# A change to a kernel

A Trainium2 kernel in Tile. Each change is traced through the code before it is run; then its result is given, and at the end why.

## The inputs

From the reference program:

~~~python
D_MODEL = 1024
BATCH = 1
SEQ = 1024
DEPTH = 1
D_PLE = 256
D_FF = 2816
NH_M = 4
DV_M = D_MODEL // 8
DK_M = DV_M // 2
CHUNK_M = 64
CONV_W = 4
NH_F = 8
DH_F = D_MODEL // 16
Q_BLOCK = 128
D_MIX = NH_M * DV_M + NH_F * DH_F
IN_SIZES = (2 * NH_M * DK_M, NH_M * DV_M, NH_M * DV_M, 2 * NH_M,
            NH_F * DH_F, NH_F * DH_F, NH_F * DH_F, NH_F)
N_IN = sum(IN_SIZES)
EPS = 1e-6
MLSTM_F_BIAS = 3.0
FOX_F_BIAS = 2.0
kernel_name = "hymba_mlstm_fox_macaron"
_drawn_inputs = setup_inputs
def setup_inputs(seed: int = 0) -> dict:
    key = jax.random.key(seed)
    ks = jax.random.split(key, 24)
    f32 = jnp.float32
    def nrm(k, shape, fan_in):
        return jax.random.normal(k, shape, f32) * fan_in ** -0.5
    def gain(k, n):
        return 1.0 + 0.02 * jax.random.normal(k, (DEPTH, n), f32)
    b_gates = jnp.concatenate(
        [0.1 * jax.random.normal(ks[9], (DEPTH, NH_M), f32),
         MLSTM_F_BIAS + 0.1 * jax.random.normal(ks[10], (DEPTH, NH_M), f32)], axis=-1)
    return {
        "x": jax.random.normal(ks[0], (BATCH, SEQ, D_MODEL), f32),
        "p": jax.random.normal(ks[1], (DEPTH, BATCH, SEQ, D_PLE), f32),
        "ffn1_norm": gain(ks[2], D_MODEL),
        "ffn1_w_gate": nrm(ks[3], (DEPTH, D_MODEL, D_FF), D_MODEL),
        "ffn1_w_up": nrm(ks[4], (DEPTH, D_MODEL, D_FF), D_MODEL),
        "ffn1_w_down": nrm(ks[5], (DEPTH, D_FF, D_MODEL), D_FF),
        "mix_norm": gain(ks[6], D_MODEL),
        "w_in": nrm(ks[7], (DEPTH, D_MODEL, N_IN), D_MODEL),
        "conv_qk": nrm(ks[8], (DEPTH, CONV_W, 2 * NH_M * DK_M), CONV_W),
        "b_mlstm_gates": b_gates,
        "b_fox_f": FOX_F_BIAS + 0.1 * jax.random.normal(ks[11], (DEPTH, NH_F), f32),
        "mlstm_out_norm": gain(ks[12], NH_M * DV_M),
        "fox_out_norm": gain(ks[13], NH_F * DH_F),
        "w_out": nrm(ks[14], (DEPTH, D_MIX, D_MODEL), D_MIX),
        "ffn2_norm": gain(ks[15], D_MODEL),
        "ffn2_w_gate": nrm(ks[16], (DEPTH, D_MODEL, D_FF), D_MODEL),
        "ffn2_w_up": nrm(ks[17], (DEPTH, D_MODEL, D_FF), D_MODEL),
        "ffn2_w_down": nrm(ks[18], (DEPTH, D_FF, D_MODEL), D_FF),
        "ple_gate_norm": gain(ks[19], D_MODEL),
        "w_ple_gate": nrm(ks[20], (DEPTH, D_MODEL, D_MODEL), D_MODEL),
        "w_ple_proj": nrm(ks[21], (DEPTH, D_PLE, D_MODEL), D_PLE),
        "ple_proj_norm": gain(ks[22], D_MODEL),
        "final_norm": 1.0 + 0.02 * jax.random.normal(ks[23], (D_MODEL,), f32),
    }
def setup_inputs(seed=0):
    import zlib
    import numpy as np
    out = dict(_drawn_inputs(seed))
    spreads = {}
    factors = {'ffn1_norm': 5.541,
     'mix_norm': 2.888,
     'mlstm_out_norm': 58.832,
     'fox_out_norm': 35.842,
     'ffn2_norm': 8.0,
     'ple_gate_norm': 64.0,
     'ple_proj_norm': 60.92,
     'final_norm': 8.47}
    for name, (base, spread) in spreads.items():
        noise = np.random.default_rng([zlib.crc32(name.encode()), seed]).standard_normal(out[name].shape)
        drawn = base * np.exp(spread * noise) if base else spread * noise
        out[name] = __import__('jax').numpy.asarray(drawn.astype(out[name].dtype))
    for name, factor in factors.items():
        out[name] = (out[name] * factor).astype(out[name].dtype)
    return out
~~~

## The kernel

This version passes the check below. Parts that the changes do not touch are left out, as marked.

~~~python
import itertools
from contextlib import ExitStack
import concourse.bass as bass
import concourse.tile as tile
from concourse import mybir
from concourse._compat import with_exitstack
from concourse.masks import make_identity
F32 = mybir.dt.float32
F32R = mybir.dt.float32r
AF = mybir.ActivationFunctionType
ALU = mybir.AluOpType
AX = mybir.AxisListType
PSUM = bass.MemoryType.PSUM
P = 128
S = 1024
# ... lines 16 to 23 left out
class Net:
    def __init__(self, ctx, tc):
# ... lines 26 to 31 left out
        self.rp = pool("rp", bufs=4)
        self.wp = pool("wp", bufs=4)
        self.xp = pool("xp", bufs=4)
# ... lines 35 to 42 left out
        self.tD = self.dp.tile([P, 3, 4, 512], F32, tag="tD", name="tD")
# ... lines 44 to 49 left out
        r = self.rp.tile([P, KT, P], F32, tag="raw", name="raw")
# ... lines 51 to 53 left out
        r = self.rp.tile([P, D], F32, tag="raw", name="raw")
        self.nc.sync.dma_start(out=r, in_=w[r0:r0 + P, :])
        return r
    def split(self, raw, pool=None, tag="w", aside=False, bufs=None):
        pool = pool or self.wp
        shape = list(raw.shape)
        hi, lo = (pool.tile(shape, F32R, tag=tag + n, name=tag + n, **({"bufs": bufs} if bufs else {})) for n in ("hi", "lo"))
        self.split_from(hi, lo, raw, aside)
        return hi, lo
    def split2(self, raw, aside=False):
        return [self.split(raw[:, 4 * j:4 * j + 4, :], aside=aside) for j in range(2)]
    def row_bcast(self, row, name):
        t = self.rp.tile([P, row.shape[-1]], F32, tag="raw", name=name)
        self.nc.sync.dma_start(out=t, in_=row.partition_broadcast(P))
        return t
    def acc(self, name="acc"):
        return self.ps.tile([P, 512], F32, tag="acc", name=name, bufs=1)
# ... lines 71 to 80 left out
    def split_from(self, hi, lo, src, aside=False):
        self.nc.scalar.copy(out=hi, in_=src)
# ... lines 83 to 95 left out
        return tuple(self.xp.tile([P, 4, 512], F32R, tag=t, name=t) for t in ("xhi", "xlo"))
    def new_xt(self):
        return [[self.xunit() for _ in range(2)] for _ in range(2)]
    def normer(self, src, gain, dst):
        nc = self.nc
        queue = []
        def rows(i):
            xn = self.rp.tile([P, D], F32, tag="raw", name="xn")
            self.norm_rows(src(i), gain, xn)
            queue.append((i, xn))
        def transposes():
            i, xn = queue.pop(0)
            for b, (hi, lo) in enumerate(dst(i)):
                pt = self.tr()
                for j in range(4):
                    k = 4 * b + j
                    nc.tensor.transpose(pt[:, j, :], xn[:, k * P:(k + 1) * P], self.ident)
                self.split_from(hi, lo, pt)
        def step(i):
            rows(i)
            if i:
                transposes()
        step.rows, step.next = rows, transposes
        return step
    def into(self, xt):
        def dst(i):
            c = (i % 4) * P
            return [[t[:, :, c:c + P] for t in u] for u in xt[i // 4]]
        return dst
    def turned(self, B, rows):
        if "ps" in B:
            pt = B["ps"].tile([P, 512], F32, tag="pp", name="pt", bufs=5).rearrange("p (a b) -> p a b", a=4)
        else:
            pt = self.tr()
        for j in range(4):
            self.nc.tensor.transpose(pt[:, j, :], rows[:, j * P:(j + 1) * P], self.ident)
        return pt
    def wino_normer(self, src, gain, B, rows, bufs):
        nc = self.nc
        queue, kept = [], []
        def step(i):
            if i < bufs[1]:
                xn = rows.tile([P, D], F32, tag="xk", name="xn", bufs=bufs[1])
                kept.append(xn)
            else:
                xn = rows.tile([P, D], F32, tag="xn", name="xn", bufs=bufs[0])
            self.norm_rows(src(i), gain[0], xn)
            o = None
            if i >= 4 and i - 4 < bufs[1]:
                o = kept.pop(0)
            elif i >= 4:
                o = self.rp.tile([P, D], F32, tag="raw", name="xo")
                nc.sync.dma_start(out=o, in_=self.xnD[:, i - 4, :])
            queue.append((i, xn, o))
            if i:
                finish()
        def finish():
            i, xn, o = queue.pop(0)
            c = (i % 4) * P
            put = lambda name, src: self.split_from(B[name][0][:, :, c:c + P], B[name][1][:, :, c:c + P], src)
            quad = lambda t, b: t[:, b * 512:b * 512 + 512].rearrange("p (a c) -> p a c", a=4)
            pa = self.turned(B, xn[:, 0:512])
            pb = self.turned(B, xn[:, 512:1024])
            a, b = quad(xn, 0), quad(xn, 1)
            if i < 4:
                put("B11", pa)
                put("B21", pb)
                nc.scalar.copy(out=a, in_=pa)
                nc.scalar.copy(out=b, in_=pb)
                if i >= bufs[1]:
                    nc.sync.dma_start(out=self.xnD[:, i, :], in_=xn)
                return
            oa, ob = quad(o, 0), quad(o, 1)
            sub = lambda d, x, y, e=nc.vector: e.tensor_tensor(out=d, in0=x, in1=y, op=ALU.subtract)
            sub(a, pa, oa)
            put("B22", pb)
            sub(b, pb, a)
            put("T1", a)
# ... lines 174 to 180 stand in the diff
        hi, lo = B[name]
        for k in range(4):
            self.nc.scalar.copy(out=hi[:, k, :], in_=lo[:, k, :].bitcast(F32))
# ... lines 184 to 190 stand in the diff
            def blk(t, k):
                if t not in st:
                    st[t] = self.raw_cols(w, (m + (t == "b")) * P)
                return st[t][:, 4 * k:4 * k + 4, :]
            def comb(name, x, y, op):
                st[name] = pools["tmp"].tile([P, 4, P], F32, tag="S", name=name, bufs=3)
                nc.vector.tensor_tensor(out=st[name], in0=x(), in1=y(), op=op)
                return st[name]
            a0 = "a0" if m == 0 else "a"
            A11, A12, A21, A22 = (lambda: blk("a", 0)), (lambda: blk("a", 1)), (lambda: blk("b", 0)), (lambda: blk("b", 1))
            S1 = lambda: comb("S1", A21, A22, ALU.add)
            S3 = lambda: comb("S3", A11, A21, ALU.subtract)
            def S2():
                return st["S2"] if "S2" in st else comb("S2", lambda: st["S1"], A11, ALU.subtract)
            def S4():
                S2()
                return comb("S4", A12, lambda: st["S2"], ALU.subtract)
            t2k = lambda name, tag, bufs=2: pools["tmp"].tile([P, 512], F32, tag=tag, name=name, bufs=bufs)
            add = lambda d, x, y: nc.vector.tensor_tensor(out=d, in0=x, in1=y, op=ALU.add)
            def slot(r, c):
                if which == 1:
                    return t2k("t", "u" if c else "t")
                if c not in s:
                    s[c] = pools["tmp"].tile([P, 2, 512], F32, tag="s", name="s")
                s[r, c] = s[c][:, r, :]
                return s[r, c]
            def out(r, c, x, y, t):
                if y is not None:
                    add(t, x, y)
                    x = t
                if which == 0:
                    nc.scalar.activation(out=t, in_=x, func=AF.Silu)
                    return
                nc.vector.tensor_tensor(out=t, in0=x, in1=s[r, c], op=ALU.mult)
                st["H", r, c] = t
                hidden(r, c)
            def hidden(r, c):
                def put(j, x):
                    nc.sync.dma_start(out=self.hidD[:, ORDER.index(j), m // 2, :], in_=x)
                def sub(d, x, y):
                    nc.vector.tensor_tensor(out=d, in0=x, in1=y, op=ALU.subtract)
                t = st["H", r, c]
                if (r, c) == (1, 0):
                    put(2, t)
                    x = pools["x"].tile([P, 512], F32, tag="x", name="x")
                    sub(x, t, st["H", 0, 0])
                    put(3, x)
                    return
                if r == c:
                    put(1 + 3 * r, t)
                if ("H", 0, 1) in st and ("H", 1, 1) in st:
                    x = pools["x"].tile([P, 512], F32, tag="x", name="x")
                    h0, h1, h2 = st["H", 0, 0], st["H", 0, 1], st["H", 1, 1]
                    sub(x, h0, h1)
                    put(7, x)
                    add(h1, h1, h2)
                    put(5, h1)
                    sub(h0, h1, h0)
                    put(6, h0)
            def block01():
                if "C" in st and "U2" in st:
                    out(0, 1, st["C"], st["U2"], st["U2"])
            def after(n, acc):
                if n == 1:
                    st["u"] = t2k("p1", "p1", 1)
                    nc.scalar.copy(out=st["u"], in_=acc)
                elif n == 2:
                    out(0, 0, acc, st["u"], slot(0, 0))
                elif n == 5:
                    st["t5"] = slot(1, 1)
                    nc.scalar.copy(out=st["t5"], in_=acc)
                elif n == 3:
                    st["C"] = acc
                    block01()
                elif n == 6:
                    st["U2"] = slot(0, 1)
                    nc.scalar.copy(out=st["U2"], in_=acc)
                    block01()
                elif n == 7:
                    out(1, 1, acc, st["t5"], st["t5"])
                else:
                    out(1, 0, acc, None, slot(1, 0))
            def op(n, left, right):
                def prep():
                    if right in ("T2", "T3", "T4"):
                        st[n] = self.split(left(), pools["x"], "v", bufs=2)
                    else:
                        st[n] = self.split(left())
                def run():
                    bank = {6: 1, 7: 1, 4: 1, 3: 5}.get(n, n)
                    if bank == n:
                        st["acc", n] = pools["ps"].tile([P, 512], F32, tag="pp", name="pp", bufs=5)
                    acc = st["acc", bank]
                    (ah, al), (bh, bl) = st[n], B[right]
                    for k in range(4):
# ... lines 286 to 291 stand in the diff
            s = {}
            both = pair(m, 0, s), pair(m, 1, s)
            if m == 0:
                ops += [x[n] for n in (1, 2, 5, 3, 6, 7, 4) for x in both]
            else:
                ops += [x[n] for x in both for n in (1, 5, 6, 2, 7, 3, 4)]
        early, ahead = 4, 2
        done = ran = 0
        def prep(n):
            nonlocal done
            while done < min(n, len(ops)):
                ops[done][0]()
                done += 1
        def products(hi=len(ops)):
            nonlocal ran
            while ran < hi:
                if ran >= early:
                    prep(ran + 1 + ahead)
# ... lines 310 to 316 stand in the diff
        W = {}
        def weights(name, tiles):
            c, n = int(name[0]) - 1, int(name[1]) - 1
            W[name] = [tiles[q // 4][:, q % 4, :] for q in range(NQ)]
            for b, t in enumerate(tiles):
                q, e = 4 * b, min(4 * b + 4, NQ)
                nc.sync.dma_start(out=t[:, :e - q, :], in_=wv[c][:, q:e, n * 512:n * 512 + 512])
                yield
        xs = [t.bitcast(F32) for _ in range(3) for t in self.xunit()]
        run_all(weights("11", xs[:3]))
        sh, sl = self.xunit()
        units = [(j, q) for j in ORDER + (8,) for q in range(NQ)]
        raws, ops, p, T4 = {}, {}, {}, {}
        def quarter(c, dt=F32R):
            return p["dn"].tile([P, 4, 512], dt, tag=f"w{c}", name="w", bufs=3 + c)
        def fetch(j, q):
            e = min(q + 2, NQ)
            if j in (4, 8):
                t = p["dn"].tile([P, 2, 256], F32, tag="ar", name="ar", bufs=2)
                nc.sync.dma_start(out=t[:, :e - q, :], in_=self.hidD[:, 6, q:e, (j == 8) * 256:(j == 8) * 256 + 256])
                raws[j, q], raws[j, q + 1] = t[:, :e - q, :], None
            else:
                t = self.rp.tile([P, 2, 512], F32, tag="raw", name="ar")
                nc.sync.dma_start(out=t[:, :e - q, :], in_=self.hidD[:, ORDER.index(j), q:e, :])
                for x in range(q, e):
                    raws[j, x] = t[:, x - q, :]
        def prep(n):
            j, q = units[n]
            for u in units[n:n + 3]:
                if u not in raws:
                    fetch(*u)
            raw = raws.pop((j, q))
            w = lambda name: W[name][q]
            sub = lambda d, x, y: nc.vector.tensor_tensor(out=w(d), in0=w(x), in1=w(y), op=ALU.subtract)
            if j in (4, 8):
                if raw is not None:
                    e = raw.shape[1]
                    p["a"] = [p["dn"].tile([P, 2, 256], F32R, tag=t, name=t, bufs=2) for t in ("ah", "al")]
                    self.split_from(*(t[:, :e, :] for t in p["a"]), raw)
                if j == 4:
                    if q % 4 == 0:
                        p["t4"] = [quarter(c) for c in (0, 1)]
                    T4[q] = [t[:, q % 4, :] for t in p["t4"]]
                    self.split_from(T4[q][0], T4[q][1], W["22"][q])
                ops[n] = [t[:, q % 2, :] for t in p["a"]], T4[q]
                return
            if j == 5:
                sub("11", "12", "11")
            elif j == 6:
                sub("11", "22", "11")
            a = self.split(raw.rearrange("p (a c) -> p a c", a=4))
            a = [t.rearrange("p a c -> p (a c)") for t in a]
            b = sh[:, n % 4, :], sl[:, n % 4, :]
            self.split_from(b[0], b[1], w({1: "11", 2: "21", 5: "11", 3: "22", 6: "11", 7: "12"}[j]))
            if j == 3:
                sub("12", "22", "12")
            elif j == 6:
                sub("22", "21", "11")
            ops[n] = a, b
        yield
        done = 2
        for n in range(done):
            prep(n)
        yield
        with tc.tile_pool(reuse_waits="tile", name="dn", bufs=1, side="right") as dn, \
# ... lines 382 to 390 left out
            def evict(j, i):
                a = acc[i]
                if j == 1:
                    nc.scalar.copy(out=u[i], in_=a)
                    return lambda: upd(i, 0, u[i])
                elif j in (2, 3):
                    upd(i, j == 3, a)
                elif j == 5:
                    upd(4 + i, 1, a)
                    upd(i, 1, a)
                elif j == 6:
                    nc.vector.tensor_tensor(out=u[i], in0=a, in1=u[i], op=ALU.add)
                    return lambda: upd(i, 1, u[i])
                elif j == 7:
# ... lines 405 to 408 left out
            for n, (j, q) in enumerate(units):
                while done < min(n + 3, len(units)):
                    prep(done)
# ... lines 412 to 414 left out
                (ah, al), (bh, bl) = ops.pop(n)
                tiles = {4: (0, 1), 8: (2, 3)}.get(j, range(4))
                rest = []
                for x, i in enumerate(tiles):
# ... lines 419 to 422 left out
                    if q == NQ - 1:
                        rest.append(evict(j, i))
# ... lines 425 to 429 left out
    def ffn(self, h, gain, w_gate, w_up, w_down, norms, hook, bufs, rest, early=False, release=None, home=None):
        back = home or (lambda i: self.hD[:, i, :])
        B = {n: self.xunit() for n in ("B11", "B21", "B22", "T1")}
        pools = {}
        prepare, products = self.swiglu(B, w_gate, w_up, pools)
        with ExitStack() as ctx:
# ... lines 436 to 439 left out
            with ExitStack() as rows:
                h[NT - 2:] = self.residual(rows)
                g = []
                load_gain = lambda: g.append(self.row_bcast(gain, "gain"))
                step = self.wino_normer(lambda i: h[i], g, B, pool("nr", rows, bufs=1, side="right"), bufs)
                if early:
                    working()
                norms(step, prepare, products, pools, load_gain)
                if not early:
                    working()
                    products(2)
                step.last()
                products(4)
                prepare(8)
                if home is None:
                    for i in (NT - 2, NT - 1):
                        self.nc.sync.dma_start(out=back(i), in_=h[i])
            if release:
                release()
            pools["x"] = xb = pool("xb", bufs=1, side="right")
            for n in ("T2", "T3", "T4"):
                B[n] = tuple(xb.tile([P, 4, 512], F32R, tag=n + t, name=n + t) for t in ("hi", "lo"))
                self.nc.sync.dma_start(out=B[n][1].bitcast(F32), in_=self.tD[:, int(n[1]) - 2, :, :])
            for n, name in enumerate(("T2", "T3", "T4")):
                products(6 + n)
                self.wino_rest(B, name)
            down = self.down(h, w_down, hook)
            products(products.total - 6)
            next(down)
            products(products.total - 2)
            next(down)
            products()
        h[NT - 2:] = self.residual(rest)
        for i in (NT - 2, NT - 1):
            self.nc.sync.dma_start(out=h[i], in_=back(i))
        run_all(down)
    def ple_rows(self, p, w_proj, ps):
        nc = self.nc
        with self.tc.tile_pool(reuse_waits="tile", name="pe", bufs=1, side="right") as pe:
            def rows(i):
                pt = self.tr()
                for k in range(2):
                    nc.tensor.transpose(pt[:, k, :], pr[i][:, k * P:(k + 1) * P], self.ident)
                ph, pl = (pe.tile([P, 2, P], F32R, tag=n, name=n, bufs=2) for n in ("ph", "pl"))
                self.split_from(ph, pl, pt[:, 0:2])
                return ph, pl
            pv = p.rearrange("(i p) d -> p i d", p=P)
            pr, raw = {}, []
            def load_p(lo, hi):
                t = self.rp.tile([P, hi - lo, DPLE], F32, tag="raw", name="pr")
                nc.sync.dma_start(out=t, in_=pv[:, lo:hi, :])
                for i in range(lo, hi):
                    pr[i] = t[:, i - lo, :]
            load_p(0, 1)
            raw.append(self.raw_rows(w_proj, 0))
            yield
            raw.append(self.raw_rows(w_proj, P))
            nxt = rows(0)
            w = [self.split(raw[0], pe, "wp0")]
            yield
            load_p(1, 4)
            w.append(self.split(raw[1], pe, "wp1"))
            yield
            load_p(4, 8)
            yield
            for i in range(NT):
                ph, pl = nxt
                if i + 1 < NT:
                    nxt = rows(i + 1)
                o = self.rp.tile([P, D], F32, tag="raw", name="pp")
                for nh in range(2):
                    cs = slice(nh * 512, nh * 512 + 512)
                    acc = ps.tile([P, 512], F32, tag="pp", name="pp", bufs=5)
                    for k in range(2):
                        self.mm3(acc, ph[:, k, :], pl[:, k, :], w[k][0][:, cs], w[k][1][:, cs], k == 0, k == 1)
                    nc.scalar.copy(out=o[:, cs], in_=acc)
                    if nh == 1:
                        nc.sync.dma_start(out=self.ppD[:, i, :], in_=o)
                    yield
def weave(main, fill, frac):
    a = b = 0.0
    live = True
    for cost in main:
        if cost is None:
            b += next(fill, 0.0) or 0.0
            continue
        a += cost
        while live and b < frac * a:
            cost = next(fill, -1)
            if cost is None:
                break
            live = cost != -1
            b += cost
    for cost in fill:
        assert cost is not None
def proj_stream(N, w, xt, jobs, bank=None, begun=None, aside=False):
    def get(j):
        c = jobs[j][0]
        return N.split2(N.raw_cols(w, c) if isinstance(c, int) else c(), aside)
    nxt = begun or get(0)
    for j, (_, sink, ready) in enumerate(jobs):
        cur = nxt
        while ready is not None and not ready():
            yield None
        if begun and j == 0:
            sink(0, None)
            if len(jobs) > 1:
                nxt = get(1)
        for half in range(1 if begun and j == 0 else 0, 2):
            acc = bank() if bank else N.acc("pj")
            for k in range(KT):
                (hi, lo), (xh, xl), j4 = cur[k // 4], xt[half][k // 4], k % 4
                N.mm3(acc, hi[:, j4, :], lo[:, j4, :], xh[:, j4, :], xl[:, j4, :], k == 0, k == KT - 1)
                yield 0.65
            if half == 0 and j + 1 < len(jobs):
                nxt = get(j + 1)
            sink(half, acc)
def run_all(gen):
    for _ in gen:
        pass
C_MQK, C_MV, C_MO, C_MIF, C_FQ, C_FK, C_FV, C_FF = 0, 512, 1024, 1536, 1544, 2056, 2568, 3080
NCH = 8
BIG = -(2.0 ** 100)
class Mix:
    def __init__(self, N, a):
        self.N, self.tc, self.nc = N, N.tc, N.nc
        self.a = a
        self.w = a["w_in"][0]
    def consts(self, pool):
        nc, N = self.nc, self.N
        self.ident_r = pool.tile([P, P], F32R, tag="ident_r", name="ident_r")
        nc.vector.tensor_copy(out=self.ident_r, in_=N.ident)
        m = N.rp.tile([P, P], F32, tag="raw", name="mask")
        nc.vector.memset(m, 0.0)
        nc.gpsimd.affine_select(out=m, in_=m, pattern=[[-1, P]], compare_op=ALU.is_ge, fill=BIG, base=0,
                                channel_multiplier=1)
        self.mask_r = pool.tile([P, P], F32R, tag="mask_r", name="mask_r")
        nc.vector.tensor_copy(out=self.mask_r, in_=m)
        rows = N.rp.tile([24, P], F32, tag="raw", name="prow")
        nc.sync.dma_start(out=rows[0:16, :], in_=self.a["conv_qk"][0].rearrange("j (c p) -> (j c) p", p=P))
        nc.sync.dma_start(out=rows[16:20, :], in_=self.a["mlstm_out_norm"][0].rearrange("(c p) -> c p", p=P))
        nc.sync.dma_start(out=rows[20:24, :], in_=self.a["fox_out_norm"][0].rearrange("(c p) -> c p", p=P))
# ... lines 582 to 585 left out
    def begin(self, xt):
# ... lines 587 to 589 left out
        for j, w in enumerate(self.begun):
# ... lines 591 to 595 left out
            o = N.rp.tile([P, 512], F32, tag="raw", name="begun")
            nc.scalar.copy(out=o, in_=acc)
# ... lines 598 to 600 left out
        raw = N.rp.tile([P, KT, P], F32, tag="raw", name="raw_g")
# ... lines 602 to 607 left out
    def gates(self, xt, keep, gp, bank):
# ... lines 609 to 634 left out
        B = t("A")
# ... lines 636 to 641 left out
        nc.scalar.copy(out=lf0[z], in_=lf[32:36])
        nc.scalar.copy(out=b0[z], in_=B[32:36])
# ... lines 644 to 667 left out
        nc.scalar.copy(out=X[z], in_=e[z])
# ... lines 669 to 691 left out
        ch, cl, nh, nl = (t(n, F32R) for n in ("T1", "T2", "T3", "lf"))
# ... lines 693 to 695 left out
        nc.vector.tensor_scalar(out=nh[f], in0=ch[f].bitcast(F32), scalar1=-1.0, scalar2=None, op0=ALU.mult)
        nc.vector.tensor_scalar(out=nl[f], in0=cl[f].bitcast(F32), scalar1=-1.0, scalar2=None, op0=ALU.mult)
        for j, src in enumerate((ch, cl, nh, nl)):
# ... lines 699 to 711 left out
    def mlstm(self, xt, keep):
        nc, N = self.nc, self.N
        with ExitStack() as ctx:
# ... lines 715 to 724 left out
            def qk_sink(ct):
                def sink(half, acc):
# ... lines 727 to 733 left out
                    else:
                        nc.scalar.copy(out=zh, in_=acc)
# ... lines 736 to 745 left out
            def v_sink(hd):
                def sink(half, acc):
                    vt = mt.tile([P, 512], F32, tag="vt", name="vt")
                    nc.scalar.copy(out=vt, in_=acc)
                    turned.append((vt, half, hd))
# ... lines 751 to 757 left out
            def o_sink(hd):
                def sink(half, acc):
                    nc.scalar.copy(out=G1[:, hd, half * 512:half * 512 + 512], in_=acc)
                    if half == 1 and hd % 2 == 1:
                        nc.scalar.activation(out=G1[:, hd - 1:hd + 1, :], in_=G1[:, hd - 1:hd + 1, :], func=AF.Sigmoid)
                        opened.append(hd // 2)
# ... lines 764 to 879 left out
    def put_y(self, pool, k, half, src, gain=None, bufs=2, tags=("yhi", "ylo")):
# ... lines 881 to 887 left out
        cs = slice(half * 512, half * 512 + 512)
        nc.sync.dma_start(out=N.yD[:, k, 0, cs], in_=hi.bitcast(F32))
        nc.sync.dma_start(out=N.yD[:, k, 1, cs], in_=lo.bitcast(F32))
    def fox(self, xt, xw):
        nc, N = self.nc, self.N
        mm = nc.tensor.matmul
        with self.tc.tile_pool(reuse_waits="tile", name="xk", bufs=1) as xk, self.tc.tile_pool(reuse_waits="tile", name="xt", bufs=2) as xq, \
# ... lines 895 to 897 left out
            for s in range(NSET):
# ... lines 899 to 901 left out
                sets.append((q1, k1, q2, k2))
            V = {}
            def q_sink(p):
                def sink(half, acc):
                    cs = slice(half * 512, half * 512 + 512)
                    for a in range(2):
# ... lines 908 to 912 left out
                        nc.scalar.mul(out=q1[src, cs], in_=acc[src], mul=0.125)
                        nc.vector.scalar_tensor_tensor(out=q1[lo, cs], in0=acc[src], scalar=0.125,
                                                       in1=q1[src, cs].bitcast(F32), op0=ALU.mult, op1=ALU.subtract)
# ... lines 916 to 918 left out
            def k_sink(p):
                def sink(half, acc):
                    cs = slice(half * 512, half * 512 + 512)
                    for a in range(2):
# ... lines 923 to 927 left out
                        nc.scalar.copy(out=k1[src, cs], in_=acc[src])
                        if half == 1:
                            nc.sync.dma_start(out=k1[lo, :].bitcast(F32), in_=k1[src, :].bitcast(F32))
                        nc.vector.tensor_tensor(out=k2[0:64, cs], in0=acc[src], in1=k1[src, cs].bitcast(F32), op=ALU.subtract)
# ... lines 932 to 934 left out
            def v_sink(p):
                def sink(half, acc):
# ... lines 937 to 939 left out
                    nc.scalar.copy(out=vt, in_=acc)
                    later(1, lambda: back(vt, half))
                def back(vt, half):
# ... lines 943 to 947 left out
                    nc.scalar.copy(out=vv[:, :, 0:4:3, :], in_=pv)
# ... lines 949 to 955 left out
            def scores(hd, qb):
# ... lines 957 to 959 left out
                for i in (2 * qb, 2 * qb + 1):
# ... lines 961 to 965 left out
                    for s, (s0, s1) in enumerate(segs):
                        ps = xps.tile([P, 512], F32, tag="S", name="sc", bufs=3)[:, 0:s1 - s0]
# ... lines 968 to 973 left out
                        sc.append(ps)
# ... lines 975 to 983 left out
                    pm.append(pr)
                    yield 0.1 + 2 * n * 0.00043
                return pm
            def values(hd, qb, pm):
                p, a = divmod(hd, 2)
                ot = xps.tile([P, 256], F32, tag="ot", name="ot")
                def products(jj, th, tl):
# ... lines 991 to 998 left out
                    if last:
                        cs = slice(qb * 256, qb * 256 + 256)
                        hi, lo = slice(64 * a, 64 * a + 64), slice(64 - 64 * a, 128 - 64 * a)
                        tmp = xq.tile([P, 256], F32, tag="tmp", name="tmp", bufs=1)
                        nc.scalar.copy(out=tmp[hi], in_=ot[lo])
                        nc.vector.tensor_tensor(out=O[p][hi, cs], in0=ot[hi], in1=tmp[hi], op=ALU.add)
# ... lines 1005 to 1008 left out
                for jj in range(qb + 1):
# ... lines 1010 to 1022 left out
                    later(3, lambda jj=jj, th=th, tl=tl: products(jj, th, tl))
                    yield 0.45 + tick()
            steps, queue = [0], []
            def later(n, fn):
                queue.append((steps[0] + n, fn))
# ... lines 1028 to 1080 left out
            bank = lambda: xps.tile([P, 512], F32, tag="S", name="pj", bufs=3)
            run_all(proj_stream(N, self.w, xt, jobs(0), bank))
            self.wf = []
            def weights():
                k = len(self.wf)
                if k < 4 and done["head"] >= 6 + k // 2:
# ... lines 1087 to 1089 left out
                    self.wf.append(w)
            banks = itertools.cycle((lambda: xps.tile([P, 512], F32, tag="acc", name="acc"), N.acc))
# ... lines 1092 to 1099 left out
    def out_m(self, between, bank):
# ... lines 1101 to 1103 left out
        for half in range(2):
            cs = slice(half * 512, half * 512 + 512)
            for part in range(2):
                nc.sync.dma_start(out=y[half][part].bitcast(F32), in_=N.yD[:, 0:4, part, cs])
        for k in range(4):
            raw = N.raw_rows(self.a["w_out"][0], k * P)
            for nh in range(2):
                N.split_from(w[nh][0][:, k, :], w[nh][1][:, k, :], raw[:, nh * 512:nh * 512 + 512], True)
        for i in range(NT):
            hr = N.rp.tile([P, D], F32, tag="raw", name="hr")
# ... lines 1114 to 1116 left out
            for nh in range(2):
                cs = slice(nh * 512, nh * 512 + 512)
                acc = bank()
                for k in range(4):
                    N.mm3(acc, yh[:, k, ts], yl[:, k, ts], w[nh][0][:, k, :], w[nh][1][:, k, :], k == 0, k == 3)
                    yield 1.05
                nc.vector.tensor_tensor(out=hr[:, cs], in0=acc, in1=hr[:, cs], op=ALU.add)
            nc.sync.dma_start(out=N.hD[:, i, :], in_=hr)
            between()
    def out_f(self, h, after):
        nc, N = self.nc, self.N
        with self.tc.tile_pool(reuse_waits="tile", name="wo", bufs=1) as wo, self.tc.tile_pool(reuse_waits="tile", name="wops", bufs=1, space=PSUM) as ps:
            y = []
            def load_y():
                c = len(y) * 256
                y.append([wo.tile([P, 4, 256], F32R, tag=t, name=t, bufs=2) for t in ("yfh", "yfl")])
# ... lines 1133 to 1135 left out
            for i in range(NT):
# ... lines 1137 to 1140 left out
                for nh in range(2):
                    cs = slice(nh * 512, nh * 512 + 512)
                    acc = ps.tile([P, 512], F32, tag="o", name="acc", bufs=4)
                    (yh, yl) = y[i // 2]
                    for k, (wh, wl) in enumerate(self.wf):
                        N.mm3(acc, yh[:, k, ts], yl[:, k, ts], wh[:, cs], wl[:, cs], k == 0, k == 3)
                    nc.vector.tensor_tensor(out=h[i][:, cs], in0=acc, in1=h[i][:, cs], op=ALU.add)
                after(i)
def embed(N, h, w, proj_norm, final_norm, out, xg):
    nc, tc = N.nc, N.tc
    with tc.tile_pool(reuse_waits="tile", name="pg", bufs=1) as pg, tc.tile_pool(reuse_waits="tile", name="pps", bufs=1, space=PSUM) as ps:
# ... lines 1152 to 1155 left out
        for i in range(NT):
            t = N.rp.tile([P, D], F32, tag="raw", name="t")
            nc.sync.dma_start(out=t, in_=N.ppD[:, i, :])
            ss = N.sp.tile([P, 1], F32, tag="ss", name="ss")
            o = pg.tile([P, D], F32, tag="o", name="o", bufs=2)
            nc.scalar.activation(out=o, in_=t, func=AF.Square, accum_out=ss)
            v = N.sp.tile([P, 1], F32, tag="v", name="v")
            nc.vector.tensor_scalar(out=v, in0=ss, scalar1=1.0 / D, scalar2=EPS, op0=ALU.mult, op1=ALU.add)
            r = N.rsqrt(v)
            nc.vector.scalar_tensor_tensor(out=t, in0=t, scalar=r, in1=g_proj, op0=ALU.mult, op1=ALU.mult)
            xi = xg(i)
            last = i == NT - 1
            s2 = N.sp.tile([P, 2], F32, tag="dn2", name="s2")
            for nh in range(2):
                if nh == 1:
                    xg(i, True)
                cs = slice(nh * 512, nh * 512 + 512)
                acc = ps.tile([P, 512], F32, tag="g", name="g", bufs=3)
                for k in range(KT):
                    (hi, lo), (wh, wl), j4 = xi[k // 4], w[k // 4][nh], k % 4
                    N.mm3(acc, hi[:, j4, :], lo[:, j4, :], wh[:, j4, :], wl[:, j4, :], k == 0, k == KT - 1)
                s = N.rp.tile([P, 512], F32, tag="raw", name="s")
                nc.scalar.activation(out=s, in_=acc, func=AF.Sigmoid)
                nc.vector.tensor_tensor(out=s, in0=s, in1=t[:, cs], op=ALU.mult)
                nc.vector.tensor_tensor(out=h[i][:, cs], in0=s, in1=h[i][:, cs], op=ALU.add)
                nc.scalar.activation(out=o[:, cs], in_=h[i][:, cs], func=AF.Square, accum_out=s2[:, nh:nh + 1])
                if last:
                    nc.vector.tensor_tensor(out=t[:, cs], in0=h[i][:, cs], in1=g_fin[:, cs], op=ALU.mult)
            v = N.sp.tile([P, 1], F32, tag="v", name="v")
            nc.vector.tensor_tensor(out=v, in0=s2[:, 0:1], in1=s2[:, 1:2], op=ALU.add)
            nc.vector.tensor_scalar(out=v, in0=v, scalar1=1.0 / D, scalar2=EPS, op0=ALU.mult, op1=ALU.add)
            r = N.rsqrt(v)
            for nh in range(2):
                cs = slice(nh * 512, nh * 512 + 512)
                if last and nh == 0:
                    nc.scalar.mul(out=o[:, cs], in_=t[:, cs], mul=r)
                elif last:
                    nc.vector.tensor_scalar(out=o[:, cs], in0=t[:, cs], scalar1=r, scalar2=None, op0=ALU.mult)
                else:
                    nc.vector.scalar_tensor_tensor(out=o[:, cs], in0=h[i][:, cs], scalar=r, in1=g_fin[:, cs],
                                                   op0=ALU.mult, op1=ALU.mult)
                nc.sync.dma_start(out=out[i * P:(i + 1) * P, cs], in_=o[:, cs])
@with_exitstack
def layer(ctx, tc, x, p, ffn1_norm, ffn1_w_gate, ffn1_w_up, ffn1_w_down, mix_norm, w_in, conv_qk,
          b_mlstm_gates, b_fox_f, mlstm_out_norm, fox_out_norm, w_out, ffn2_norm, ffn2_w_gate, ffn2_w_up,
          ffn2_w_down, ple_gate_norm, w_ple_gate, w_ple_proj, ple_proj_norm, final_norm, out):
    nc = tc.nc
    N = Net(ctx, tc)
    M = Mix(N, dict(w_in=w_in, conv_qk=conv_qk, b_mlstm_gates=b_mlstm_gates, b_fox_f=b_fox_f,
                    mlstm_out_norm=mlstm_out_norm, fox_out_norm=fox_out_norm, w_out=w_out))
    xv = x[0].rearrange("(i p) d -> p i d", p=P)
    with tc.tile_pool(reuse_waits="tile", name="h1", bufs=1) as hp, ExitStack() as end:
        h = [hp.tile([P, D], F32, tag=f"h{i}", name="h") for i in range(NT - 2)] + [None, None]
        rows = lambda i: h[i]
        def norms(step, prepare, products, pools, gain):
            fill = N.ple_rows(p[0, 0], w_ple_proj[0], pools["ps"])
            load = lambda i: nc.sync.dma_start(out=h[i], in_=xv[:, i, :])
            next(fill)
            load(0)
            next(fill)
            gain()
            load(1)
            next(fill)
            for i in range(2, 4):
                load(i)
            next(fill)
            for i in range(4, NT):
                load(i)
            i, n = 0, 0
            for c in "fffsfsfffffswfsffsffspfpfsfffps":
                if c == "s":
                    step(i)
                    i += 1
                elif c == "f":
                    next(fill, None)
                elif c == "w":
                    prepare()
                else:
                    n += 1
                    products(n)
            for _ in fill:
                pass
        state = {}
        def hook(j, q):
            store = lambda i: nc.sync.dma_start(out=N.hD[:, i, :], in_=h[i])
            if j == 7 and q < 4:
                store(q)
            if (j, q) == (7, 4):
                M.consts(N.cp)
            if (j, q) == (7, 7):
                state["gm"] = N.row_bcast(mix_norm[0], "gm")
            if (j, q) == (4, 0):
                state["xt"] = N.new_xt()
                state["step"] = N.normer(rows, state["gm"], N.into(state["xt"]))
            steps = {(4, 1): 0, (4, 4): 1, (4, 8): 2, (8, 0): 3, (8, 3): 4, (8, 6): 5}
            if (j, q) in steps:
                state["step"](steps[j, q])
            if j == 8 and q < 2:
                store(4 + q)
            if (j, q) == (8, 8):
                state["begun"] = M.begin(state["xt"])
                next(state["begun"])
            if (j, q) == (8, NQ - 1):
                state["step"](6)
                store(6)
                next(state["begun"])
                state["step"](7)
                store(7)
                for _ in range(13):
                    next(state["begun"])
        N.ffn(h, ffn1_norm[0], ffn1_w_gate[0], ffn1_w_up[0], ffn1_w_down[0], norms, hook, (4, 4), end, True, home=lambda i: xv[:, i, :])
        xt = state["xt"]
        state["step"].next()
        run_all(state["begun"])
    with tc.tile_pool(reuse_waits="tile", name="keep", bufs=1) as keep:
        M.mlstm(xt, keep)
    late = ExitStack()
    M.fox(xt, late.enter_context(tc.tile_pool(reuse_waits="tile", name="xw", bufs=1, side="right")))
    hp = ctx.enter_context(tc.tile_pool(reuse_waits="tile", name="h2", bufs=1))
    h = [hp.tile([P, D], F32, tag=f"h{i}", name="h") for i in range(NT - 2)] + [None, None]
    rows = lambda i: h[i]
    xs, wg, state = {}, [], {}
    def new_xg(i):
        xs[i] = [tuple(N.wp.tile([P, 4, P], F32R, tag=t, name="g" + t) for t in ("whi", "wlo")) for _ in range(2)]
        return xs[i]
    def gate_weight(k):
        if k % 4 == 0:
            wg.append([N.xunit() for _ in range(2)])
        raw = N.raw_rows(w_ple_gate[0], k * P)
        for nh in range(2):
            wh, wl = wg[k // 4][nh]
            N.split_from(wh[:, k % 4, :], wl[:, k % 4, :], raw[:, nh * 512:nh * 512 + 512])
    def hook(j, q):
        if (j, q) == (7, 0):
            state["step"] = N.normer(rows, N.row_bcast(ple_gate_norm[0], "gpl"), new_xg)
        at = {(7, 2): 0, (7, 4): 1, (7, 6): 2, (7, 8): 3, (8, 0): 4, (8, 2): 5, (8, 4): 6, (8, 6): 7}
        if (j, q) in at:
            gate_weight(at[j, q])
        if j == 8 and q in (7, 9):
            state["step"].rows(q // 9)
    def norms(step, prepare, products, pools, gain):
        gain()
        def each(i):
            if i == 2:
                prepare()
            step(i)
        M.out_f(h, each)
    N.ffn(h, ffn2_norm[0], ffn2_w_gate[0], ffn2_w_up[0], ffn2_w_down[0], norms, hook, (2, 3), ctx, release=late.close)
    def next_xg(i, between=False):
        step = state["step"]
        if between:
            if i + 1 < NT:
                step.next()
            return
        if i == 0:
            step.next()
        if i + 2 < NT:
            step.rows(i + 2)
        return xs[i]
    embed(N, h, wg, ple_proj_norm[0], final_norm, out[0], next_xg)
_INS = ["x", "p", "ffn1_norm", "ffn1_w_gate", "ffn1_w_up", "ffn1_w_down", "mix_norm", "w_in", "conv_qk",
        "b_mlstm_gates", "b_fox_f", "mlstm_out_norm", "fox_out_norm", "w_out", "ffn2_norm", "ffn2_w_gate",
        "ffn2_w_up", "ffn2_w_down", "ple_gate_norm", "w_ple_gate", "w_ple_proj", "ple_proj_norm", "final_norm"]
def kernel(**inputs):
    import numpy as np
    import concourse.bacc as bacc
    from concourse.bass_utils import run_bass_kernel_spmd
    nc = bacc.Bacc("TRN2", target_bir_lowering=False, num_devices=1)
    arrays, args = {}, []
    for name in _INS:
        a = np.ascontiguousarray(inputs[name])
        arrays[f"in_{name}_dram"] = a
        args.append(nc.dram_tensor(f"in_{name}_dram", a.shape, mybir.dt.from_np(a.dtype), kind="ExternalInput").ap())
    out = nc.dram_tensor("out_0_dram", (1, S, D), F32, kind="ExternalOutput").ap()
    with tile.TileContext(nc) as tc:
        layer(tc, *args, out)
    r = run_bass_kernel_spmd(nc, [arrays], core_ids=[0])
    return r.results[0]["out_0_dram"]
~~~

## The check

Each version is built for the chip and then run in the instruction-level simulator with its race detector on. The run must end, and the outputs must be finite and agree with the reference within bounds. A version can fail by a data race, a semaphore race, a deadlock, NaN or inf, wrong values, a read of memory that it has not written, or a refusal by the build. The simulator fills memory that was never written with NaN and refuses most reads of bytes that still belong to an earlier tile. Tile gives a tile its slot at its first write; tiles of one tag take their slots in the order in which the code first writes them, while other ready work may be reordered; a deadlock over slots is found when the kernel is built.

## Change 1, to the kernel above

~~~diff
--- before.py
+++ after.py
@@ -174,7 +174,7 @@
             sub(oa, b, oa, nc.gpsimd)
             sub(ob, ob, b, nc.gpsimd)
             for n, t in enumerate((b, oa, ob)):
-                (nc.gpsimd if n else nc.sync).dma_start(out=self.tD[:, n, :, c:c + P], in_=t)
+                nc.sync.dma_start(out=self.tD[:, n, :, c:c + P], in_=t)
         step.last = finish
         return step
     def wino_rest(self, B, name):
@@ -184,7 +184,7 @@
             self.nc.vector.tensor_tensor(out=lo[:, k, :], in0=lo[:, k, :].bitcast(F32), in1=hi[:, k, :].bitcast(F32), op=ALU.subtract)
     def swiglu(self, B, w_gate, w_up, pools):
         nc = self.nc
-        ops = []
+        ops, early_loads = [], []
         def pair(m, which, s):
             w = (w_gate, w_up)[which]
             st = {}
@@ -286,6 +286,7 @@
                         self.mm3(acc, ah[:, k, :], al[:, k, :], bh[:, k, :], bl[:, k, :], k == 0 and bank == n, k == 3, bank != n)
                     after(n, acc)
                 return prep, run
+            early_loads.append(lambda t: blk(t, 0))
             return {1: op(1, lambda: blk(a0, 0), "B11"), 2: op(2, lambda: blk(a0, 1), "B21"), 5: op(5, S1, "T1"), 3: op(3, S4, "B22"),
                     6: op(6, S2, "T2"), 7: op(7, S3, "T3"), 4: op(4, A22, "T4")}
         for m in range(0, DFF // P, 2):
@@ -310,7 +311,13 @@
                 ops[ran][1]()
                 ran += 1
         products.total = len(ops)
-        return lambda n=early: prep(n), products
+        def prepare(n=early):
+            prep(n)
+            for t in "ba"[:len(early_loads)]:
+                for load in early_loads[:2]:
+                    load(t)
+            early_loads.clear()
+        return prepare, products
     def down(self, h, w_down, hook):
         nc, tc = self.nc, self.tc
         wv = w_down.rearrange("(q c p) n -> c p q n", c=2, p=P)
~~~

### Trace

1. The hunks, in order.
   - `wino_normer.finish`: the three stores of `(b, oa, ob)` to `self.tD[:, n, :, c:c + P]` all go out on `nc.sync`; before, the second and third went on `nc.gpsimd`.
   - `swiglu`: a new list `early_loads`.
   - `pair`: appends `lambda t: blk(t, 0)`, which may call `raw_cols`, so it touches pool `rp`, tag "raw", shape [P, KT, P].
   - Return value: `prepare` runs `prep(n)`, then calls the first two entries for "b" and then "a", then clears the list. Buffers: up to four "raw" tiles.

2. Stores. Is a plain fp32 store legal on the sync queue? The Trainium skill lists plain load and store as what SP issues (the DMA page), with no cast here. The destinations are three different `n` planes, so the stores do not overlap. `ob` and `oa` are written by `nc.gpsimd` subtracts and then read by a DMA; Tile draws that dependency from the tile accesses. Reads of `tD` come later through `B[n][1]`, also tracked. Nothing fails here.

3. Names in the new loop. `pair(m, 0, s), pair(m, 1, s)` is called for every even `m` before `prepare` exists, so `early_loads[:2]` are the gate and up pairs of m = 0. `"ba"[:len(early_loads)]` is "ba" on the first call and "" after `clear()`. The lambda closes over its own `st`, `w` and `m`, so "b" loads column block 1 and "a" column block 0. For m = 0 the first ops use the separate name "a0", so `st["a"]` is still absent and a real load follows. Later `blk("b", ..)` and `blk("a", ..)` find these tiles with the right contents. The values are right; what remains is their lifetime.

4. Slots. `self.rp = pool("rp", bufs=4)`, and `raw_cols` asks for tag "raw" with no override. First `prepare()` therefore writes, in order: a0g, a0u, then bg, bu, ag, au. The last four alone fill the tag. When are they released?
   - bg and bu are read by S1 (op 5), S3 (op 7) and `A22` (op 4).
   - ag and au are read by S2 and S4 (ops 3 and 6) and S3 (op 7).
   - The m = 0 order is `(1, 2, 5, 3, 6, 7, 4) for x in both`, so op 7 is ops[10], ops[11] and op 4 is ops[12], ops[13].

   Those preps are written only after `prepare(8)`, in later `products` calls. Without the change the same b, b, a, a loads came in `prepare(8)`, after the norms were done. So the question is what else asks for a "raw" slot in between.

5. First FFN, string `"fffsfsfffffswfsffsffspfpfsfffps"`. `fill` is `ple_rows`; four `next(fill)` calls bring it to its 16 half-steps. Before "w" there are 3 + 1 + 5 = 9 "f", so halves 0 to 8 have been written: row tile o4 has its first half. After "w" the remaining halves 9 to 15 are written. Half 9 ends o4. Halves 10, 12 and 14 begin `o = self.rp.tile([P, D], F32, tag="raw", name="pp")` for i = 5, 6, 7. These three first writes come after au in the tag's order. Can the older holders give way? `gain` ends with the last `norm_rows`, and the `load_p(4, 8)` tile with `rows(7)`; neither needs o5. So the four prefetched tiles do get all four slots, and o5 then needs one of them released.

6. Can bg or bu be released early? Op 4's split goes to `pools["x"], "v", bufs=2` since its `right` is "T4". The v order is 6g, 6u, 7g, 7u, 4g, 4u, so 4g needs the slot of 6g or 6u or 7g to be freed by a matmul run against T2 or T3. Those are filled from `self.tD`, for which every `finish` of the normer must end, and they run on "pp" PSUM banks.

7. Those banks: `acc = ps.tile([P, 512], F32, tag="pp", name="pp", bufs=5)` in `ple_rows`, and the same tag in `op.run`, both from `pools["ps"]`. A PLE accumulator is released by `nc.scalar.copy(out=o[:, cs], in_=acc)`. With o5 stuck, halves 10 and 11 keep two banks, halves 12 and 13 (o6) two more. The fifth can still serve step transposes in turn and op 1g, written at the first "p". Then half 14 takes the fifth for o7. All five now wait on "raw" slots. The next "pp" tile is op 1u, written at the second "p", and it cannot start. Every later product, T2 and T3 ones included, queues behind it. bg and bu stay held.

8. Can ag or au escape by vector work alone? Each needs its S3, written to tag "S" with `bufs=3`, in the order S1g, S1u, S2g, S4g, S2u, S4u, S3g, S3u. Op 1g has run, so the four-deep `wp` tag lets 5g's split happen, and S1g goes once S2g is made. S4g takes its slot. S2u then needs another: S1u is its own input, S2g is kept for op 6, and S4g waits for 3g's split. The `wp` order is 1g, 1u, 2g, 2u, 5g, 5u, 3g; 5u needs 1u's operands freed, and 1u is the op without a bank. So S2u, and S3g after it, are never written. ag and au stay held too.

9. The circle: o5 waits on a "raw" slot; the slot waits on preps that need `wp`, "S" and "v" slots; those wait on op 1u and later products; op 1u waits on a "pp" bank; the banks wait on copies into o5, o6 and o7. Lines 436 to 439, where `B["ps"]` may be set, are left out. If `turned` used `self.tr()` instead, halves 10 to 13, 1g and half 14 would still use up the five banks before 1u.

10. Second FFN, briefly: `prepare()` comes at i = 2 with `bufs` (2, 3), and `xo` at i = 7 asks for tag "raw" behind the same four tiles. Step 7's `finish` needs `xo`, and T2 to T4 need that `finish`, so this place has a circle of its own. It is met later than the first.

11. Weighing. The store change is harmless, and the prefetched bytes are the right ones. Moving the four loads ahead of three more row tiles of a four-slot tag makes a wait that no reordering breaks, since first writes in a tag keep the code's order. No wrong value can come first. The forecast is a deadlock over slots, found at build time, in the first FFN.

Verdict before the run: it deadlocks (chance of passing: 4 in 100).

### Result

The version deadlocked.

~~~text
DeadlockException: Deadlock detected!
Tile pp_403 (needed by I-411, InstTensorCopy from kernel.py::522) is waiting for a slot of tag 'raw' of pool 'rp' (bufs=4); all of that tag's slots are held by raw_355, raw_357, raw_359, raw_361.
Tile xhi_3736 (needed by I-3742, InstDMACopy from kernel.py::330) is waiting for a slot of tag 'xhi' (without tag= or offset=, a tile's tag is its name) of pool 'xp' (bufs=4); all of that tag's slots are held by xhi_103, xhi_105, xhi_107, xhi_109.
Tile xlo_3737 (needed by I-3743, InstDMACopy from kernel.py::330) is waiting for a slot of tag 'xlo' (without tag= or offset=, a tile's tag is its name) of pool 'xp' (bufs=4); all of that tag's slots are held by xlo_104, xlo_106, xlo_108, xlo_110.
Tile pp_515 (needed by I-516, InstMatmult from kernel.py::77) is waiting for a slot of tag 'pp' (without tag= or offset=, a tile's tag is its name) of pool 'fps' (bufs=5); all of that tag's slots are held by pp_404, pp_412, pp_453, pp_461, pp_499.
Tile whi_668 (needed by I-670, InstTensorCopy from kernel.py::82) is waiting for a slot of tag 'whi' (without tag= or offset=, a tile's tag is its name) of pool 'wp' (bufs=4); all of that tag's slots are held by whi_343, whi_347, whi_351, whi_662.
Tile S2_680 (needed by I-681, InstTensorTensor from kernel.py::197) is waiting for a slot of tag 'S' of pool 'ft' (bufs=3); all of that tag's slots are held by S1_666, S2_672, S4_674.
If the tiles on a line above must be live at the same time, raise bufs= for their tag or give some of them another tag.
  line 1337, in kernel: with tile.TileContext(nc) as tc:
~~~

## Trying a fix

Step 9 found this circle: `pp_403` is o5, `raw_355` to `raw_361` the four prefetched tiles, `pp_515` op 1u's bank. A repair must leave "raw" slots for o5 to o7, and for step 10's `xo`; prefetching only the two "b" tiles leaves two.

~~~diff
--- before.py
+++ after.py
@@ -314,7 +314,6 @@
         def prepare(n=early):
             prep(n)
-            for t in "ba"[:len(early_loads)]:
-                for load in early_loads[:2]:
-                    load(t)
+            for load in early_loads[:2]:
+                load("b")
             early_loads.clear()
         return prepare, products
~~~

Two "raw" slots outlast `gain` and the `load_p(4, 8)` tile, so o5 to o7 rotate, their banks free and op 1u runs. The "a" tiles come in `prepare(8)`, in the original order. In the second FFN `gain`, bg and bu leave one slot for `xo`. No memory is added. The remaining risk is a scratch "raw" tile in a left-out line, or a race that the deadlock hid behind the moved stores; neither seems likely. Chance of passing: 85 in 100.

The patched version passed the check.

The run confirms that two "b" tiles fit; it was not run on a chip. The patch cures the fault; it gives up prefetching the two "a" tiles and keeps the store change. The try's "`pp_515` op 1u's bank" is likely false: counting ids from pp_499 makes it half 14's accumulator, with op 1u queued behind it. "step 10's `xo`" rests on a circle that no run tested. The store change was not tested alone.

## Why change 1 failed

The deciding rule is that first writes of one tag keep the code's order; it comes from the check's description. Four tiles with late readers, written ahead of o5, therefore cannot give way to it. Before the change these loads came in `prepare(8)`, after the last `ple_rows` tile. The patch loads only "b" early and leaves "a" to that place.

On a chip. The build stops while the instructions are being ordered, so no program exists and nothing reaches a chip.

The trace in hindsight. The forecast was right. Steps 4 and 5 decided it: four prefetched tiles in a four-slot tag, then o5. Step 8's chain matches the "S" and "whi" holders.

Step 7 is false: "Then half 14 takes the fifth for o7" and "All five now wait on "raw" slots". Op 1g's accumulator keeps the fifth bank, because `{6: 1, 7: 1, 4: 1, 3: 5}` adds ops 6, 7 and 4 into it. So four banks wait on "raw", and half 14 is the likely waiter for a bank. Step 9 repeats it: "copies into o5, o6 and o7" should be o5 and o6, for four banks; the fifth waits on ops 6, 7 and 4.

Step 9 also weighed left-out lines; the order of ids among the bank holders fits halves 10 to 13 and op 1g, with no "pt" among them. Step 10's second circle was not run, and the step does not establish it: it never shows that ag and au stay held there. No PLE rows block the banks in that FFN, and ops 1 and 2 need only B11 and B21, so S3 may be written and free a slot before `xo`.

To carry over. When loads are moved earlier in a tag with few slots, list every tile of that tag first written between the new place and the loads' last reader, and follow what each blocked write keeps held. Count an accumulator as held until its last read, which comes after the last product that adds into it: here the copy into o5 or o6 for halves 10 to 13, and the read after op 4 for op 1g, through the `bank` map.
